# A change to a kernel

A Trainium2 kernel in Tile. Each change is traced through the code before it is run; then its result is given, and at the end why.

## The inputs

From the reference program:

~~~python
D_MODEL = 1024
BATCH = 1
SEQ = 256
DEPTH = 1
CTX_LEN = 256
GRID_W = 64
CHUNK = 64
EPS = 1e-6
HG_DK = 128
HG_HEADS = D_MODEL // HG_DK
HG_DV = D_MODEL // HG_HEADS
HG_FDIM = HG_HEADS * HG_DK
HG_VDIM = HG_HEADS * HG_DV
ML_HEADS = 4
ML_DV = D_MODEL // ML_HEADS
ML_DK = ML_DV // 2
ML_QKDIM = ML_HEADS * ML_DK
ML_VDIM = ML_HEADS * ML_DV
CONV_W = 5
N_GROUPS = 4
EXPERTS_PER_GROUP = 8
N_EXPERTS = N_GROUPS * EXPERTS_PER_GROUP
TOP_K = 2
D_EXPERT = 512
SEG_SIZES = (HG_FDIM, HG_FDIM, HG_FDIM, HG_VDIM, HG_VDIM,
             ML_QKDIM, ML_QKDIM, ML_VDIM, 2 * ML_HEADS, 2 * ML_HEADS, ML_VDIM,
             D_MODEL, D_MODEL)
SEG_OFFSETS = tuple(int(o) for o in np.cumsum(SEG_SIZES))
D_IN = SEG_OFFSETS[-1]
ML_F_OFFSET = SEG_OFFSETS[8]
F_GROUP_W = 128
F_WIDTH = D_MODEL // 2
F_GROUPS = F_WIDTH // F_GROUP_W
D_INNER = (3 * D_MODEL) // 2
SSD_HEAD_DIM = 64
SSD_HEADS = D_INNER // SSD_HEAD_DIM
SSD_GROUPS = 4
D_STATE = 128
CONV_W_2 = 3
CHUNK_2 = 128
def setup_inputs(seed=0):
    out = dict(first_inputs(seed))
    for name, value in second_inputs(seed + 1).items():
        if name != "x":
            out[name + "_2"] = value
    return out
def setup_inputs(seed=0):
    import zlib
    import numpy as np
    out = dict(_drawn_inputs(seed))
    spreads = {}
    factors = {'norm1_g': 3.444,
     'norm2_g': 4.703,
     'hg_lb_logits': 3.125,
     'hg_norm_g': 3.387,
     'ml_conv_b': 6.155,
     'ml_norm_g': 8.0,
     'b_group': 3.417,
     'b_router': 4.895,
     'norm_ffn_post_2': 4.01}
    for name, (base, spread) in spreads.items():
        noise = np.random.default_rng([zlib.crc32(name.encode()), seed]).standard_normal(out[name].shape)
        drawn = base * np.exp(spread * noise) if base else spread * noise
        out[name] = jnp.asarray(drawn.astype(out[name].dtype))
    for name, factor in factors.items():
        out[name] = (out[name] * factor).astype(out[name].dtype)
    return out
~~~

## The kernel

This version passes the check below. Parts that the changes do not touch are left out, as marked.

~~~python
from contextlib import ExitStack, contextmanager, nullcontext
from collections import deque
from itertools import chain, cycle
import numpy as np
import concourse.bacc as bacc
import concourse.bass as bass
import concourse.tile as tile
from concourse import mybir
from concourse.bass import ds
from concourse._compat import with_exitstack
from concourse.bass_utils import run_bass_kernel_spmd
F32 = mybir.dt.float32
# ... lines 13 to 16 left out
OP = mybir.AluOpType
# ... lines 18 to 174 left out
class Prog:
# ... lines 176 to 242 left out
    def keep(self, shape, name, dt=F32, lasting=False):
        pool = self.cp if lasting else self.specs[-1][0]
        return pool.tile(shape, dt, name=self.name(name))
# ... lines 246 to 250 left out
    def rsqrt(self, y, s, meanwhile=None):
# ... lines 252 to 254 left out
        nc.scalar.activation(y, b, AF.Exp, scale=-0.5)
# ... lines 256 to 356 left out
def mod_cols(pr, cname, img, bname, dst, j):
# ... lines 358 to 364 left out
    nc.vector.tensor_add(dst[:, 4 * j:4 * j + 4].rearrange("p (a r) -> p a r", r=2),
                         q[:, 0:4].rearrange("p (a r) -> p a r", r=2),
                         b[:, :, None].to_broadcast([128, 2, 2]))
def mod_row(pr, cname, img, j0, bias, norm, dst, j):
# ... lines 369 to 371 left out
    for n in (bias, norm):
# ... lines 373 to 382 left out
def modulations(pr):
    nc, ins = pr.nc, pr.ins
    pr.mod1, pr.mod2 = (pr.keep([128, 96], n, lasting=True) for n in ("mod1", "mod2"))
    pr.gains = {n: pr.dram.tile([1, 1024], F32, name=pr.name(n)) for n in ("g1", "g2", "m1", "m2")}
    pr.which = {"c1": 0, "c2": 1}
    pr.modsil = pr.keep([128, 8, 32], "sil", lasting=True)
# ... lines 389 to 410 left out
    pr.nc.sync.dma_start(t, bass.AP(tensor=ap.tensor, offset=ap.offset, ap=[[0, 128], [1, 1024]]))
# ... lines 412 to 430 left out
def in_turn(pr, steps, after=None):
# ... lines 432 to 452 left out
def modulated_T(pr, xh, gain, shift, tag):
    nc = pr.nc
    H = []
    for k2 in range(4):
# ... lines 457 to 463 left out
        for b in range(2):
            k = 2 * k2 + b
            nc.scalar.activation(v[:, 256 * b:256 * b + 256], p[:, 256 * b:256 * b + 256], AF.Identity,
                                 scale=gain(k), bias=shift(k))
# ... lines 468 to 471 left out
def clamped(pr, dst, src, bias):
    pr.nc.vector.tensor_scalar(dst, src, bias, -80.0, op0=OP.add, op1=OP.max)
def sigmoid(pr, dst, src):
    nc = pr.nc
    nc.scalar.activation(dst, src, AF.Exp, scale=-1.0)
    nc.scalar.activation(dst, dst, AF.Ln, bias=1.0)
    nc.scalar.activation(dst, dst, AF.Exp, scale=-1.0)
def block1_mix(pr):
    nc, ins = pr.nc, pr.ins
    own = deque([pr.half(n, "wa") for n, c in (("w", 3), ("za", 3), ("zb", 2)) for _ in range(2 * c)])
    pr.modraw = lambda: own.popleft() if own else None
# ... lines 483 to 491 left out
    A1 = pr.keep([128, 8, 2], "A1")
# ... lines 493 to 495 left out
    for j in range(4):
        more(2)
        k = slice(2 * j, 2 * j + 2)
        nc.vector.scalar_tensor_tensor(A1[:, k], m1[:, 1, k], 1.0,
                                       pr.P("n1g")[:, k, None].to_broadcast([128, 2, 2]),
# ... lines 501 to 507 left out
    nc.vector.tensor_sub(ex.rearrange("p (j d) -> p j d", j=2), lg,
                         mx[:, None, :].to_broadcast([128, 2, 16]))
    nc.scalar.activation(ex, ex, AF.Exp)
# ... lines 511 to 513 left out
    lb = pr.keep([128, 16], "lb")
    nc.vector.tensor_mul(lb, ex[:, 0:16], sm)
    om = pr.keep([128, 16], "om")
    nc.vector.tensor_scalar(om, lb, -1.0, 1.0, op0=OP.mult, op1=OP.add)
    pr.lb, pr.om = lb, om
# ... lines 519 to 560 left out
    pr.moe = [Weights(pr, *block1_weights(pr)), Weights(pr, *block2_weights(pr))]
# ... lines 562 to 594 left out
    pr.x = x
    xs = pr.keep([128, 2, 4], "xs")
    pr.A2 = pr.keep([128, 8], "A2", lasting=True)
# ... lines 598 to 617 left out
    pr.r2 = pr.rstd(xs, 1024, pr.keep([128, 2], "r2", lasting=True))
    pr.L = pr.new("e", "L", w=72).rearrange("p (t e) -> p t e", t=2)
# ... lines 620 to 622 left out
def gla_project(pr, g, G, fm, tm, lat, both):
    nc = pr.nc
    for d, s in enumerate(("hff", "hfb")):
# ... lines 626 to 631 left out
        nc.scalar.activation(f, k, AF.Exp, scale=-1.0)
        nc.scalar.activation(l1, f, AF.Ln, bias=1.0)
        for b in range(2):
            H = 8 * d + 2 * g + b
            o = slice(512 * b, 512 * b + 512)
            nc.scalar.activation(f[:, o], f[:, o], AF.Ln, bias=1.0, scale=pr.lb[:, H:H + 1])
        nc.vector.tensor_sub(f, f, l1)
        nc.vector.scalar_tensor_tensor(k, k, -1.0, l1, op0=OP.mult, op1=OP.subtract)
        nc.scalar.activation(k, k, AF.Exp)
# ... lines 641 to 651 left out
    for a in range(2):
        nc.vector.tensor_add(v[:, 512 * a:512 * a + 512].rearrange("p (t f) -> p t f", t=2),
                             ps[a].rearrange("p (t f) -> p t f", t=2),
                             pr.bhi[:, None, 256 * g:256 * g + 256].to_broadcast([128, 2, 256]))
# ... lines 656 to 671 left out
def halves(pr, tag, name, dt=F32):
    return cut2(pr.new(tag, name, dt))
def gla(pr, g, G, ya):
# ... lines 675 to 690 left out
    for d in range(2):
# ... lines 692 to 696 left out
        nc.scalar.activation(cu, cu, AF.Exp)
# ... lines 698 to 724 left out
    ef = bfv[:, :, 0, 127:128].to_broadcast([128, 2, 128])
    eb = bbv[:, :, 1, 0:1].to_broadcast([128, 2, 128])
    def level(m, K, Q):
# ... lines 728 to 732 left out
        rf = fv[:, :, 0, m - 1:m].to_broadcast([128, X2, m])
        rb = bv[:, :, 1, 0:1].to_broadcast([128, X2, m])
# ... lines 735 to 738 left out
        nc.scalar.activation(K, K, AF.Exp)
        nc.scalar.activation(Q, Q, AF.Exp)
# ... lines 741 to 768 left out
    nc.scalar.activation(K, K, AF.Exp)
    nc.gpsimd.tensor_mul(hc(K)[:, :, 0], hc(K)[:, :, 0], kc4(kf)[:, :, 0])
    nc.gpsimd.tensor_mul(hc(K)[:, :, 1], hc(K)[:, :, 1], kc4(kb)[:, :, 1])
    nc.scalar.activation(hc(Q)[:, :, 0], bbv[:, :, 0], AF.Exp)
    nc.scalar.activation(hc(Q)[:, :, 1], bfv[:, :, 1], AF.Exp)
# ... lines 774 to 793 left out
    nc.vector.tensor_mul(ACv, p, pr.const("eye32")[:, None, :].to_broadcast([128, 4, 32]))
    for li, m in enumerate((1, 2, 4, 8, 16)):
# ... lines 796 to 799 left out
        nc.vector.copy_predicated(ACv, pr.lvmask[:, None, 32 * li:32 * li + 32].to_broadcast([128, 4, 32]), p)
# ... lines 801 to 810 left out
    for Q in (QF, QB):
        nc.scalar.activation(Q, Q, AF.Exp)
# ... lines 813 to 839 left out
def head_norm(pr, o, n, w, y, sq):
# ... lines 841 to 847 left out
    nc.vector.tensor_mul(y.rearrange("p (h w) -> p h w", h=n), o.rearrange("p (h w) -> p h w", h=n),
                         r[:, :, None].to_broadcast([128, n, w]))
    return y
def mlstm_project(pr, ml, fm, tm, lat, both):
# ... lines 852 to 858 left out
    def colmajor(u, h, p, bi):
        nc.scalar.activation(u[:, h, 2:258].rearrange("p (w r) -> p r w", r=4),
                             p[:, 0:256].rearrange("p (r w) -> p r w", r=4), AF.Identity, bias=bi)
    uc, uk = (pr.new("G", n, shape=[128, 4, 260]) for n in ("uc", "uk"))
    def fill(u, h):
        p = fm("mk", h, both)
        bi = pr.P("b_mk", h, 1)
        nc.scalar.activation(uc[:, h, 2:258], p[:, 256:512], AF.Identity, bias=bi)
# ... lines 867 to 873 left out
    nc.scalar.activation(li, p[0:64], AF.Identity, bias=pr.P("b_mg", 0, 1)[0:64])
    nc.scalar.activation(xf, p[64:128], AF.Identity, bias=pr.P("b_mg", 1, 1)[0:64])
# ... lines 876 to 895 left out
def conv_silu(pr, U, c0, grid, scale, eng):
    nc = pr.nc
    cw = pr.P("cw1").rearrange("p (c j) -> p c j", j=5)
    cb = pr.P("cb1")
    y = None
    for h2 in range(2):
        a2 = pr.small(512, "cv")
        for b in range(2):
            h = 2 * h2 + b
            c, u, a = c0 + h, U[:, h], a2[:, 256 * b:256 * b + 256]
            eng.tensor_scalar(a, u[:, 0:256], cw[:, c, 0:1], cb[:, c:c + 1], op0=OP.mult, op1=OP.add)
# ... lines 907 to 923 left out
def mlstm(pr, ml):
# ... lines 925 to 934 left out
    nc.scalar.activation(e, a, AF.Exp)
# ... lines 936 to 947 left out
    nc.vector.scalar_tensor_tensor(lf, x, 0.0, l1, op0=OP.min, op1=OP.subtract)
# ... lines 949 to 968 left out
    nc.scalar.activation(wt, rc, AF.Exp, bias=nm)
# ... lines 970 to 996 left out
    nc.scalar.activation(col[:, 128:256], p[:, 128:256], AF.Exp, scale=-1.0)
    nc.vector.tensor_copy(col[:, 256:384], p[:, 256:384])
    p = pr.ps("t")
    nc.tensor.matmul(p[:, 0:64], m0.to_broadcast([64, 128]), pr.ident[0:64, 0:64], start=True, stop=True)
# ... lines 1001 to 1004 left out
    for h in range(4):
# ... lines 1006 to 1023 left out
        for d in range(2):
            r = 32 * d + h
            nc.tensor.matmul(pm[:, 256 * d:256 * d + 256], pr.ident[0:64, r:r + 1].to_broadcast([64, 128]),
                             nM, start=True, stop=True)
        qi = pr.small(512, "qi")
        for d in range(2):
            c = 384 + 32 * d + h
            nc.scalar.activation(qi[:, 256 * d:256 * d + 256], pm[:, 256 * d:256 * d + 256], AF.Exp,
                                 bias=col[:, c:c + 1])
        nc.vector.tensor_mul(qi.rearrange("p (d t) -> p d t", d=2), qi.rearrange("p (d t) -> p d t", d=2),
                             q[:, None, 256 * h:256 * h + 256].to_broadcast([128, 2, 256]))
        E = pr.new(("zb", "zd")[h % 2], "E")[:, 0:1024]
        for t in range(2):
            Et = E[:, 512 * t:512 * t + 512]
            nc.vector.tensor_add(Et, pm, mask[:, 512 * t:512 * t + 512])
            for d in range(2):
                c = 64 * t + 32 * d + h
                nc.scalar.activation(Et[:, 256 * d:256 * d + 256], Et[:, 256 * d:256 * d + 256], AF.Exp,
                                     bias=col[:, c:c + 1])
# ... lines 1043 to 1045 left out
            nc.vector.tensor_mul(Et.rearrange("p (d t) -> p d t", d=2), Et.rearrange("p (d t) -> p d t", d=2),
                                 pq[:, None, 0:256].to_broadcast([128, 2, 256]))
# ... lines 1048 to 1072 left out
def onehot_first(pr, oh, v, m):
    nc = pr.nc
    n = v.shape[-1]
    nc.vector.tensor_tensor(oh, v, m[:, :, None].to_broadcast([128, 2, n]), op=OP.is_equal)
    nc.vector.tensor_mul(oh, oh, pr.const("iota")[:, None, 0:n][:, :, ::-1].to_broadcast([128, 2, n]))
    c = pr.small(2, "ohm")
    nc.vector.tensor_reduce(c, oh, AX.X, OP.max)
    nc.vector.tensor_tensor(oh, oh, c[:, :, None].to_broadcast([128, 2, n]), op=OP.is_equal)
def router_fold(pr, img, n, gain, shift, bias=None):
# ... lines 1082 to 1085 left out
    for k in range(8):
        nc.tensor.matmul(p, shift(k).to_broadcast([128, 128]), w[:, n * k:n * k + n], start=k == 0, stop=k == 7)
    b = pr.small(n, "rb")
    if bias is None:
        nc.vector.tensor_copy(b, p)
    else:
        nc.vector.tensor_add(b, p, bias)
    w3 = w.rearrange("p (k e) -> p k e", k=8)
    nc.vector.tensor_mul(w3, w3, gain[:, :, None].to_broadcast([128, 8, n]))
# ... lines 1095 to 1117 left out
def selection(pr, P, pos, lo, hi):
    for t in range(2):
        i = pr.nc.vector.tensor_tensor(P[t][:, 32 * lo:32 * hi].rearrange("p (e j) -> p e j", j=32),
                                       pr.const("iota")[:, None, :].to_broadcast([128, hi - lo, 32]),
                                       pos[:, t, lo:hi, None].to_broadcast([128, hi - lo, 32]), op=OP.is_equal)
    return i
def gathered(pr, xhl, P, lo, n, gain, shift, k, dst):
# ... lines 1125 to 1132 left out
    nc.scalar.activation(dst, p[:, 0:n], AF.Identity, scale=gain(k), bias=shift(k))
class Gather:
    def __init__(self, pr, pos, xhl, n, gain, shift, parts):
        self.pr, self.pos, self.xhl, self.gain, self.shift, self.parts = pr, pos, xhl, gain, shift, parts
# ... lines 1137 to 1165 left out
        pr.begun = pr.nc.sync.dma_start(t, ap)
# ... lines 1167 to 1170 left out
        pr.begun = pr.nc.sync.dma_start(t, ap[:, 1024 * n:1024 * n + 1024])
# ... lines 1172 to 1175 left out
        self.pr, self.pieces, self.ring, self.got = pr, pieces, deque(ring), {}
# ... lines 1177 to 1234 left out
def combine(pr, acc, PWT, y, h, first, rows=128, then=None):
# ... lines 1236 to 1247 left out
def block1_moe(pr, early):
# ... lines 1249 to 1252 left out
    L = pr.L
# ... lines 1254 to 1256 left out
    b2 = lambda t, n: t[:, :, None].to_broadcast([128, 2, n])
# ... lines 1258 to 1263 left out
    nc.scalar.activation(ge, ge, AF.Exp)
# ... lines 1265 to 1271 left out
    nc.vector.tensor_add(e4, el.rearrange("p t (g e) -> p t g e", g=4),
                         og[:, :, :, None].to_broadcast([128, 2, 4, 8]))
    em = r3(em, 32)
    O, W, E = (pr.keep([128, 2, 32], n) for n in ("O", "W", "E"))
# ... lines 1276 to 1285 left out
    pos = pr.keep([128, 2, 32], "pos")
# ... lines 1287 to 1292 left out
    with behind(pr, ready):
        wb = t2("wb")
        nc.vector.tensor_sub(wb, m8[:, :, 1], m8[:, :, 0])
        nc.scalar.activation(wb, wb, AF.Exp)
# ... lines 1297 to 1301 left out
        nc.scalar.activation(W, W, AF.Exp)
# ... lines 1303 to 1321 left out
    for pi in range(16):
# ... lines 1323 to 1333 left out
        for t in range(2):
            v = xe.P[t][:, 64 * pi:64 * pi + 64].rearrange("p (e j) -> p e j", e=2)
            d = pr.small(128, "pd")
            nc.gpsimd.tensor_mul(d.rearrange("p (e r j) -> p e r j", e=2, r=2),
                                 v[:, :, None, :].to_broadcast([128, 2, 2, 32]),
                                 W[:, t, 2 * pi:2 * pi + 2, None, None].to_broadcast([128, 2, 2, 32]))
# ... lines 1340 to 1391 left out
    pr.xh = pr.whole("w", "xn")
    nc.vector.tensor_scalar(pr.xh[0], xf[0], rr[:, 2:3], None, op0=OP.mult)
    nc.scalar.activation(pr.xh[1], xf[1], AF.Copy, scale=rr[:, 3:4])
# ... lines 1395 to 1397 left out
def overflow_list(pr, O):
# ... lines 1399 to 1412 left out
    nc.vector.tensor_tensor(lev, pr.const("iota")[:, 0:16, None].to_broadcast([128, 16, 32]),
                            tot[:, None, :].to_broadcast([128, 16, 32]), op=OP.is_gt)
# ... lines 1415 to 1417 left out
    li = pr.keep([1, 17], "li", I32)
    nc.vector.tensor_copy(li, lst[0:1, 0:17])
    return li
def overflow(pr, li, pos, W, xhl, gain, shift, x, g2):
    nc, ins = pr.nc, pr.ins
    load = lambda ap: moe_weights(pr, ap.rearrange("o p f -> (o p) f"), "h1")
    done = pr.keep([128, 32], "done")
    nc.gpsimd.memset(done, 32.0)
    n = nc.values_load(li[0:1, 16:17], min_val=0, max_val=16)
    with pr.tc.For_i(0, n, 1) as i:
# ... lines 1428 to 1434 left out
        nc.vector.tensor_scalar(pe, pe, de, None, op0=OP.subtract)
        nc.vector.tensor_scalar(de, de, 32.0, None, op0=OP.add)
        nc.vector.tensor_copy(done[:, ds(e, 1)], de)
        P = [pr.small(32, f"Px{t}", F32R) for t in range(2)]
# ... lines 1439 to 1467 left out
def conv3(pr, p, c, n_rows, dst):
    nc = pr.nc
    R, L = n_rows, 256 // n_rows
    cw = pr.P("cw2").rearrange("p (c j) -> p c j", j=3)
    u, d = (t.rearrange("p (r l) -> p r l", r=R) for t in (p[:, 0:256], dst))
    nc.scalar.activation(dst, p[:, 0:256], AF.Identity, scale=cw[:, c, 1:2], bias=pr.P("cb2", c, 1))
# ... lines 1474 to 1510 left out
def ssd_rates(pr, p):
# ... lines 1512 to 1514 left out
    nc.scalar.activation(x, p[0:64, 0:256], AF.Identity, bias=pr.P("dt", 0, 1)[0:64])
    nc.vector.scalar_tensor_tensor(e, x, -1.0, x, op0=OP.mult, op1=OP.min)
    nc.scalar.activation(e, e, AF.Exp)
# ... lines 1518 to 1520 left out
    nc.vector.tensor_scalar(da, dt, pr.a2, None, op0=OP.mult)
# ... lines 1522 to 1544 left out
def block2_prepare(pr):
    nc, ins = pr.nc, pr.ins
    m2 = pr.mod2.rearrange("p (s k r) -> p s k r", s=6, r=2)
    pr.A3 = pr.keep([128, 8, 2], "A3", lasting=True)
    nc.vector.scalar_tensor_tensor(pr.A3, m2[:, 1], 1.0,
                                   pr.P("npre")[:, :, None].to_broadcast([128, 8, 2]),
                                   op0=OP.add, op1=OP.mult)
    a = pr.keep([64, 1], "a2", lasting=True)
    nc.scalar.activation(a, pr.P("dt", 1, 1)[0:64], AF.Exp)
    nc.vector.tensor_scalar(a, a, -1.0, None, op0=OP.mult)
    pr.a2 = a
# ... lines 1556 to 1563 left out
def block2_ctx(pr):
# ... lines 1565 to 1580 left out
    nc.scalar.activation(sm, sm, AF.Exp)
# ... lines 1582 to 1588 left out
    wt = pr.keep([128, 128], "wt2")
# ... lines 1590 to 1592 left out
    pr.H0 = H0
    y, xw = None, []
    for n, j in enumerate(order + [None]):
        if y is not None:
# ... lines 1597 to 1599 left out
            for d in range(2 if i < 6 else 0):
                xw.append(pr.new("ct", "xw"))
                for t in range(2):
                    c = 64 * t + 32 * d + 4 * i
                    nc.vector.tensor_mul(heads4(xw[d][:, 256 * t:256 * t + 256]), heads4(x[:, 256 * t:256 * t + 256]),
                                         wt[:, c:c + 4, None].to_broadcast([128, 4, 64]))
# ... lines 1606 to 1633 left out
def block2_mix(pr):
# ... lines 1635 to 1648 left out
    cols = pr.keep([128, 256], "cols2")
    nc.vector.tensor_copy(cols, p[:, 0:256])
    acol = cols[:, 0:128].rearrange("p (t r) -> p t r", t=2)
    dcol = cols[:, 128:256].rearrange("p (t r) -> p t r", t=2)
    ea = pr.keep([128, 2, 64], "ea")
    nc.scalar.activation(ea, acol, AF.Exp)
    ends = pr.keep([128, 2, 24], "ends")
    p = pr.ps("t")
    for d in range(2):
        nc.tensor.matmul(p[:, 64 * d:64 * d + 64], ac[:, 127 + d:128 + d].to_broadcast([64, 128]),
                         pr.ident[0:64, 0:64], start=True, stop=True)
        nc.vector.tensor_copy(ends[:, d], p[:, 96 * d:96 * d + 24])
    wst = pr.keep([128, 2, 24], "wst")
    for d in range(2):
        nc.vector.tensor_sub(wst[:, d], ends[:, d], acol[:, d, 32 * d:32 * d + 24])
    nc.scalar.activation(wst, wst, AF.Exp)
    for d in range(2):
        nc.vector.tensor_mul(wst[:, d], wst[:, d], dcol[:, d, 32 * d:32 * d + 24])
    dec = pr.keep([128, 2, 24], "dec")
    nc.scalar.activation(dec, ends, AF.Exp)
    za = [z for _ in range(3) for z in pr.whole("za", "za")] + [pr.new("zc", "x")]
    bT, Bt, cT = (cut2(z) for z in (za[2], za[3], za[4]))
    for i in range(2):
        xbc(pr, hT, 6 + i, 4, lambda: bT[i])
        token_major(pr, bT[i], Bt[i])
    for i in range(2):
        xbc(pr, hT, 8 + i, 4, lambda: cT[i])
    CB = pr.pair("s4", "CB")
    for g in range(4):
        p = pr.ps("m")
        o = 256 * (g % 2)
        for c in range(2):
            s = slice(o + 128 * c, o + 128 * c + 128)
            nc.tensor.matmul(p[:, 128 * c:128 * c + 128], bT[g // 2][:, s], cT[g // 2][:, s], start=True, stop=True)
        for c in range(2):
            for d, m in ((0, "up"), (1, "low")):
                nc.vector.tensor_mul(CB[d][:, 256 * g + 128 * c:256 * g + 128 * c + 128],
                                     p[:, 128 * c:128 * c + 128], pr.const(m))
    pr.moe[1].fetch(2)
    xs = []
    H1 = [[], []]
    for i in range(6):
        if i % 2 == 0:
            x2 = cut2((za[0], za[1], za[6])[i // 2])
        xt = token_major(pr, xbc(pr, hT, i, 4, lambda: pr.small(512, "xb")), x2[i % 2])
        xs.append(xt)
        for d in range(2):
            xw = pr.small(256, "xw1")
            nc.gpsimd.tensor_mul(heads4(xw), heads4(xt[:, 256 * d:256 * d + 256]),
                                 wst[:, d, 4 * i:4 * i + 4, None].to_broadcast([128, 4, 64]))
            p = pr.ps("m")
            for g, h, m in segments(i):
                nc.tensor.matmul(p[:, 64 * h:64 * h + 64 * m],
                                 Bt[g // 2][:, 256 * d + 128 * (g % 2):256 * d + 128 * (g % 2) + 128],
                                 xw[:, 64 * h:64 * h + 64 * m], start=True, stop=True)
            n = 2 * i + d
            if n % 4 == 0:
                h4 = pr.half("h1", "H1") if n < 8 else pr.new("hx", "H1")
            h1 = h4[:, 256 * (n % 4):256 * (n % 4) + 256]
            nc.gpsimd.tensor_mul(heads4(h1), heads4(pr.H0[d][i]),
                                 dec[:, d, 4 * i:4 * i + 4, None].to_broadcast([128, 4, 64]))
            nc.vector.tensor_add(h1, h1, p[:, 0:256])
            H1[d].append(h1)
    dl = pr.new("g", "dl")
    dl, dw = dl[:, 0:1024], dl[:, 1024:1280]
    nc.scalar.dma_start(dl, ins["dft"][:, 0:1024])
    nc.scalar.dma_start(dw, ins["dft"][:, 1024:1280])
    u = halves(pr, "s4", "u")
    for i in range(2):
        for b in range(2):
            nc.scalar.activation(u[i][:, 256 * b:256 * b + 256], fm(ins["w_u"][2 * i + b]), AF.Copy)
    ft = [pr.new("s4", "ft", F32R) for _ in range(2)]
    fH = pair_views(ft[0]) + pair_views(ft[1])
    for g in range(4):
        z = pr.small(512, "fz")
        p = pr.ps("m")
        for t in range(2):
            nc.tensor.matmul(p[:, 256 * t:256 * t + 256],
                             u[g // 2][:, 256 * (g % 2) + 128 * t:256 * (g % 2) + 128 * t + 128],
                             dw, start=True, stop=True)
        nc.scalar.activation(z, p, AF.Copy)
        p = pr.ps("m")
        n = 0
        for t in range(2):
            for s in range(2):
                o = 512 * s + 256 * t
                nc.tensor.matmul(p[:, 0:256], z[:, 256 * t + 128 * s:256 * t + 128 * s + 128],
                                 dl[:, o:o + 256], start=n == 0, stop=n == 3)
                n += 1
        fv = pr.small(256, "fv")
        nc.vector.tensor_copy(fv, p[:, 0:256])
        nc.scalar.activation(fH[g][:, 0], fv, AF.Copy)
        nc.vector.tensor_sub(fH[g][:, 1], fv, fH[g][:, 0])
    dsk = pr.keep([128, 24], "dsk")
    bcast(pr, "dskip", dsk)
    ss = pr.keep([128, 2, 6], "ss2")
    yg = []
    z2 = cut2(za[5])
    def ssd(i):
        R = pr.pair("s4", "R")
        for d in range(2):
# ... lines 1750 to 1765 stand in the diff
        for d in range(2):
            nc.vector.tensor_mul(h3(xd[:, 512 * d:512 * d + 512]), h3(xs[i]),
                                 dcol[:, :, 32 * d + 4 * i:32 * d + 4 * i + 4, None].to_broadcast([128, 2, 4, 64]))
        y = xs[i]
        p = pr.ps("d")
        pr.tm3(ins["w_z"], 2 * i, tok, two(p))
        zz = z2[i % 2]
        nc.vector.tensor_scalar(zz, p, -80.0, None, op0=OP.max)
        sz = pr.small(512, "sz")
        sigmoid(pr, sz, zz)
        nc.gpsimd.tensor_mul(zz, zz, sz)
        yield
        for c in range(2):
            p = pr.ps("m")
            for d in range(2):
                st = pr.H0[d][i] if c == d else H1[d][i]
                for g, h, n in segments(i):
                    nc.tensor.matmul(p[:, 256 * d + 64 * h:256 * d + 64 * h + 64 * n],
                                     cT[g // 2][:, 256 * (g % 2) + 128 * c:256 * (g % 2) + 128 * c + 128],
                                     st[:, 64 * h:64 * h + 64 * n], start=True, stop=True)
            yo = pr.small(512, "yo")
            e = ea[:, c].rearrange("p (d h) -> p d h", d=2)[:, :, 4 * i:4 * i + 4, None]
            h3 = lambda t: t.rearrange("p (d h e) -> p d h e", d=2, h=4)
            nc.vector.tensor_mul(h3(yo), h3(p), e.to_broadcast([128, 2, 4, 64]))
            p = pr.ps("m")
            for h in range(4):
                for d in range(2):
                    nc.tensor.matmul(p[:, 64 * h:64 * h + 64], R[d][:, 256 * h + 128 * c:256 * h + 128 * c + 128],
                                     xd[:, 512 * d + 256 * c + 64 * h:512 * d + 256 * c + 64 * h + 64],
                                     start=d == 0, stop=d == 1)
            yc = y[:, 256 * c:256 * c + 256]
            nc.vector.tensor_mul(heads4(yc), heads4(xs[i][:, 256 * c:256 * c + 256]),
                                 dsk[:, 4 * i:4 * i + 4, None].to_broadcast([128, 4, 64]))
            nc.vector.tensor_add(yc, yc, p[:, 0:256])
            nc.gpsimd.tensor_add(yc, yc, yo[:, 0:256])
            nc.gpsimd.tensor_add(yc, yc, yo[:, 256:512])
            pr.dbg(f"y{i}{c}", yc)
            nc.gpsimd.tensor_mul(yc, yc, zz[:, 256 * c:256 * c + 256])
            junk = pr.small(256, "jk")
            nc.scalar.activation(junk, yc, AF.Square, accum_out=ss[:, c, i:i + 1])
        yg.append(y)
        yield
    def gates(n, o):
        for i in range(4):
            z = o[i // 2][:, 512 * (i % 2):512 * (i % 2) + 512]
            for b in range(2):
                f = 8 * n + 2 * i + b
                clamped(pr, z[:, 256 * b:256 * b + 256], fm(ins["w_gt"][f]), pr.P("bgate", f, 1))
                if b == 0:
                    yield
            sigmoid(pr, z, z)
            yield
    g0, g1 = pr.whole("g", "g0"), pr.whole("g", "g1")
    late = chain(gates(0, g0), gates(1, g1))
    n = 0
    for i in range(6):
        for _ in ssd(i):
            if n % 2 == 0:
                next(late, None)
            n += 1
    sr = pr.small(2, "sr")
    nc.vector.tensor_reduce(sr, ss, AX.X, OP.add)
    nc.vector.tensor_scalar(sr, sr, 1.0 / 1536, EPS, op0=OP.mult, op1=OP.add)
    rs = pr.small(2, "rs2")
    pr.rsqrt(rs, sr)
    yv = []
    for i in range(6):
        hl = pr.new("s4", "yhl", F32R)
        for t in range(2):
            nc.vector.tensor_scalar(yg[i][:, 256 * t:256 * t + 256], yg[i][:, 256 * t:256 * t + 256],
                                    rs[:, t:t + 1], None, op0=OP.mult)
        p = pr.ps("t")
        for b in range(2):
            for t in range(2):
                nc.tensor.transpose(p[:, 256 * b + 128 * t:256 * b + 128 * t + 128],
                                    yg[i][:, 256 * t + 128 * b:256 * t + 128 * b + 128], pr.ident)
        v = pr.small(512, "yv")
        for b in range(2):
            nc.scalar.activation(v[:, 256 * b:256 * b + 256], p[:, 256 * b:256 * b + 256], AF.Copy,
                                 scale=pr.P("ssdn", 2 * i + b, 1))
# ... lines 1846 to 1872 left out
    pr.A4 = pr.keep([128, 8], "A4", lasting=True)
# ... lines 1874 to 1920 left out
    pr.L = pr.new("e", "L2", w=32).rearrange("p (t e) -> p t e", t=2)
# ... lines 1922 to 1926 left out
    with behind(pr, i):
        pr.r3 = pr.rstd(xq[:, :, None], 1024, pr.keep([128, 2], "r3", lasting=True), summed)
# ... lines 1929 to 1936 left out
def block2_choice(pr, updated):
    nc = pr.nc
    x = pr.x
    b2 = lambda t: t[:, :, None].to_broadcast([128, 2, 16])
# ... lines 1941 to 1944 left out
    exp = nc.scalar.activation(aff, aff, AF.Exp)
# ... lines 1946 to 1973 left out
def block2_moe(pr, out):
# ... lines 1975 to 1997 left out
    for e in range(16):
# ... lines 1999 to 2004 left out
        for t in range(2):
            d = pr.small(128, "pd")
            nc.gpsimd.tensor_scalar(d.rearrange("p (r j) -> p r j", r=4),
                                    xe.P[t][:, None, 32 * e:32 * e + 32].to_broadcast([128, 4, 32]),
# ... lines 2009 to 2036 left out
        if e == 14:
            ss = pr.keep([128, 2, 2], "ss3")
# ... lines 2039 to 2064 left out
    pr = Prog(ctx, tc, ins, dbg)
# ... lines 2066 to 2089 left out
~~~

## The check

Each version is built for the chip and then run in the instruction-level simulator with its race detector on. The run must end, and the outputs must be finite and agree with the reference within bounds. A version can fail by a data race, a semaphore race, a deadlock, NaN or inf, wrong values, a read of memory that it has not written, or a refusal by the build. The simulator fills memory that was never written with NaN and refuses most reads of bytes that still belong to an earlier tile. Tile gives a tile its slot at its first write; tiles of one tag take their slots in the order in which the code first writes them, while other ready work may be reordered; a deadlock over slots is found when the kernel is built. The race detector takes semaphore waits and drains, with what follows from them, as order. Queue order serves between TensorE's matmuls and transposes, except in the row-tile case below; on another engine it does not order a compute instruction's write after an earlier compute instruction's read, whatever the distance. It also counts as data races, when nothing orders them, two engines on one PSUM bank and 32-partition quadrant, reads included; two matmuls from different row tiles of one tiling mode into one bank and quadrant; and two Pool instructions in which different Q7 cores both read or both write the same 16 partitions, the cores being counted from each operand's start partition. A wait on an engine's compute instruction covers its earlier compute instructions. Most reads of SBUF or PSUM bytes last written under another tensor's name are refused, padding included.

## Change 1, to the kernel above

~~~diff
--- before.py
+++ after.py
@@ -1750,16 +1750,14 @@
             nc.scalar.dma_start(R[d], bass.AP(tensor=scr.tensor, offset=scr.offset + (32 * d + 4 * i) * 256,
                                               ap=[[0, 128], [256, 4], [1, 256]]))
             Rv = R[d].rearrange("p (h c t) -> p h c t", h=4, c=2)
-            for c in range(2):
-                for h in range(4):
-                    a = 32 * d + 4 * i + h
-                    nc.vector.tensor_scalar(Rv[:, h, c], Rv[:, h, c], acol[:, c, a:a + 1], 0.0,
-                                            op0=OP.subtract, op1=OP.min)
+            a = 32 * d + 4 * i
+            nc.vector.tensor_sub(Rv, Rv, acol[:, :, a:a + 4].rearrange("p c h -> p h c")[:, :, :, None]
+                                 .to_broadcast([128, 4, 2, 128]))
             nc.scalar.activation(R[d], R[d], AF.Exp)
             for g, h, n in segments(i):
                 cb = CB[d][:, 256 * g:256 * g + 256].rearrange("p (c t) -> p c t", c=2)
-                nc.gpsimd.tensor_mul(Rv[:, h:h + n], Rv[:, h:h + n],
-                                     cb[:, None].to_broadcast([128, n, 2, 128]))
+                nc.vector.scalar_tensor_tensor(Rv[:, h:h + n], Rv[:, h:h + n], 1.0,
+                                               cb[:, None].to_broadcast([128, n, 2, 128]), op0=OP.min, op1=OP.mult)
             yield
         h3 = lambda t: t.rearrange("p (c h e) -> p c h e", c=2, h=4)
         xd = pr.new("s4", "xd")
~~~

### Trace

1. The diff has one file region, inside `ssd(i)`, in the `for d in range(2)` loop.
 - Hunk part (a): eight `nc.vector.tensor_scalar` calls on `Rv[:, h, c]` (subtract, then min 0.0) become one `nc.vector.tensor_sub` over all of `Rv`, with `acol` viewed as p, h, c and broadcast over 128 columns.
 - Part (b): the `nc.gpsimd.tensor_mul` with `cb` becomes `nc.vector.scalar_tensor_tensor` with min 1.0, then mult. The buffers are `R[d]` (tag "s4"), `cols` and `CB[d]`. No PSUM, tag or DMA changes.

2. Indices. `acol` is `cols[:, 0:128]` viewed as t=2, r=64. For i=0, d=0, a=0, so the slice is columns 0..3 of each c; the old scalar for h=2, c=1 was column 64+2, and the new view at (h=2, c=1) is also 66. For i=3, d=0, a=12 gives 12..15 and 76..79. For i=5, d=1, a=52 gives 52..55 and 116..119, inside 128. The rearranged strides are h:1, c:64, t:0. `Rv` has strides 256, 128, 1, with shape [128, 4, 2, 128]. The subtraction pairs the same elements as before.

3. Operand legality. `tensor_sub` has two SBUF tensors, each starting at partition 0, with three free dimensions. `scalar_tensor_tensor` reads `Rv[:, h:h+n]`, whose free run is contiguous (n*256), and `cb[:, None]` with a zero step over n and a contiguous 256 run. Both start in quadrant 0, so the two-input quadrant hang described on the Trainium skill's VectorE page is not met. The scalar is an immediate. Legal on the printed lines.

4. Does some byte of `Rv` miss the min and mult? `segments(i)` is on unseen lines, but the old multiply walked the same triples, and `R[d]` needed the mask on all four heads for the matmuls. The coverage of the new instruction is identical to that of the multiply it replaces.

5. Ordering. The chain is DMA into `R[d]`, Vector subtract, ScalarE Exp in place, Vector min and mult in place, then TensorE reads of `R[d]`. Each link crosses an engine and passes through one tile, so a tracked dependency exists for each. The removed Pool instruction was the previous last writer; the Vector one takes that role under the same name. `cols` and `CB` are written before the first `ssd` call. No slot is added.

6. Algebra. The old form is exp(min(x, 0))*cb and the new form is min(exp(x), 1)*cb. They agree for every real x, and even for exp(x)=inf, since min(inf, 1)=1 and 1*0=0 where the mask is zero. The final stored values are therefore finite. The intermediate store of ScalarE into `R[d]` is a different matter.

7. How large can x be when ScalarE runs `nc.scalar.activation(R[d], R[d], AF.Exp)`? The row holds the decay sum at t for 128 lanes of s, and the mask half that `CB` zeroes is where x is positive. With d=0, t=0 and s=127, x is the sum of |da| over 127 positions. In block c=1 the range is the same. Here da is `dt * pr.a2`, with `a2` equal to -exp of a parameter and dt a softplus-like rate. Fp32 exp overflows above about 88.7, so a mean |da| above about 0.70 suffices.

8. Is that mean reached? There are 24 heads and two directions. A rate near softplus(0)=0.69 with unit decay already gives about 88 over 127 positions, and a strongly decaying head with |a2| near 16 needs only dt near 0.044. The drawing of the dt and decay parameters is left out, so the magnitude is not settled by printed lines, though one head among 48 is enough. The old `OP.min` against 0.0 before the Exp removed all of it. `clamped` also limits the negative side to -80 before `Exp` with scale -1, although exp(-ln(1+inf)) would be 0 anyway; this fits a kernel kept free of inf on the way.

9. Could the later min hide it? It runs in the next instruction, on VectorE, after inf would already have been written to `R[d]` in SBUF. It protects the matmul and the output, not the intermediate write.

10. Weighing. Indices, shapes, engines and order close. The one open place is the unbounded Exp on the masked half. If the decay sum of any head passes 88.7, inf appears in `R[d]` on every schedule. If the sums stay lower, the results match the old ones. The forecast is inf on the way in the Exp of `R[d]`, with moderate confidence because the parameter range is not printed.

Verdict before the run: it produces NaN or inf (chance of passing: 39 in 100).

### Result

The version produced NaN or inf.

~~~text
NonfiniteError: dt.float32@R_1703_11760_set:[[1024, 128], [1, 1024]]_acted has 1790 nonfinite elements, 1.36566162109375%
~~~

## Trying a fix

Step 7 found this fault: `R_1703_11760_set` is an `R[d]` tile, `_acted` fits its in-place Exp, and the 1790 nonfinite elements are 1.3657 percent of 128 by 1024. The repair must bound the difference before Exp; a whole-tile min with 0.0 keeps the batching.

~~~diff
--- before.py
+++ after.py
@@ -1754,4 +1754,5 @@
             nc.vector.tensor_sub(Rv, Rv, acol[:, :, a:a + 4].rearrange("p c h -> p h c")[:, :, :, None]
                                  .to_broadcast([128, 4, 2, 128]))
+            nc.vector.tensor_scalar(R[d], R[d], 0.0, None, op0=OP.min)
             nc.scalar.activation(R[d], R[d], AF.Exp)
             for g, h, n in segments(i):
~~~

Every argument of the Exp is now at most 0.0, as before the change, so its result is at most about 1 and the later min with 1.0 changes nothing of weight. The added Vector instruction works in place on the same tile, takes no slot and covers all 1024 columns. The remaining risk is a second fault in the fused subtract or the Vector multiply that the nonfinite stop hid; steps 2 to 5 make that unlikely. Chance of passing: 93 in 100.

The patched version passed the check.

The run confirms the bound before Exp, and with it the batched subtract and Vector multiply; the patched version was not run on a chip. It cures the fault and adds no order beyond the chain through `R[d]`. It gives up a little of the batching, one more Vector instruction on the whole tile for each `d`. The later `op0=OP.min` with 1.0 now has almost nothing to bound and stays as a leftover.

## Why change 1 failed

The rule that decides the case is the checker's: values on the way must be finite, not only what the matmuls read. Before the change, `op0=OP.subtract, op1=OP.min` against 0.0 held the argument of the Exp at or below 0, also on the half that `CB` masks.

On a chip the inf would likely be harmless: min(inf, 1.0) is 1.0 and the mask multiplies it by zero. That rests on the code and on Exp giving +Inf for a finite input that overflows. Not run.

The trace in hindsight. The forecast was right. Steps 6, 7 and 9 decided it, and they hold. Step 7's "With d=0, t=0 and s=127" relies on the direction of a scan on left-out lines, and `segments(i)` in step 4 is unseen too. Step 8 left the parameter range open; the failing run, and the pass of the patched version with only the bound added, bear out that some sums exceed the limit.

To carry over. When a clamp is moved from before an Exp to after it, check the Exp's unclamped argument on the masked half too, because this checker stops on inf in an intermediate tile even where the final product is finite.
